# A change to a kernel

A Trainium2 kernel in Tile. Each change is traced through the code before it is run; then its result is given, and at the end why.

## The inputs

From the reference program:

~~~python
D_MODEL = 2048
BATCH = 1
SEQ = 512
DEPTH = 1
CHUNK = 64
FOX_HEADS = 8
FOX_HEAD_DIM = 128
FOX_WIDTH = FOX_HEADS * FOX_HEAD_DIM
Q_BLOCK = 128
FORGET_BIAS_INIT = 3.0
POOL_WINDOWS = (2, 4, 8, 16)
POOL_GROUPS = len(POOL_WINDOWS)
POOL_WIDTH = 1024
POOL_GROUP_DIM = POOL_WIDTH // POOL_GROUPS
N_BRANCHES = 2
IN_SPLITS = (
    FOX_WIDTH,
    2 * FOX_WIDTH,
    3 * FOX_WIDTH,
    3 * FOX_WIDTH + FOX_HEADS,
    3 * FOX_WIDTH + FOX_HEADS + POOL_WIDTH,
)
IN_COLS = 3 * FOX_WIDTH + FOX_HEADS + POOL_WIDTH + N_BRANCHES * D_MODEL
PEER_HEADS = 8
PEER_KEYS = 128
PEER_EXPERTS = PEER_KEYS * PEER_KEYS
PEER_QUERY_DIM = 256
PEER_HALF = PEER_QUERY_DIM // 2
PEER_TOPK = 16
PEER_TOKEN_BLOCK = 128
RMS_EPS = 1e-6
kernel_name = "hybrid_fox_pool_peer_block"
_drawn_inputs = setup_inputs
def setup_inputs(seed: int = 0) -> dict:
    key = jax.random.key(seed)
    ks = jax.random.split(key, 20)
    f32 = jnp.float32
    def nrm(k, shape, std):
        return jax.random.normal(k, shape, f32) * std
    return {
        "x": nrm(ks[0], (BATCH, SEQ, D_MODEL), 1.0),
        "norm1_g": 1.0 + nrm(ks[1], (DEPTH, D_MODEL), 0.02),
        "w_in": nrm(ks[2], (DEPTH, D_MODEL, IN_COLS), D_MODEL ** -0.5),
        "forget_bias": FORGET_BIAS_INIT + nrm(ks[3], (DEPTH, FOX_HEADS), 0.5),
        "q_norm_g": 1.0 + nrm(ks[4], (DEPTH, FOX_HEAD_DIM), 0.02),
        "k_norm_g": 1.0 + nrm(ks[5], (DEPTH, FOX_HEAD_DIM), 0.02),
        "pool_group_w": nrm(ks[6], (DEPTH, POOL_GROUPS, POOL_GROUP_DIM, POOL_GROUP_DIM),
                            POOL_GROUP_DIM ** -0.5),
        "pool_scale": 1.0 + nrm(ks[7], (DEPTH, POOL_WIDTH), 0.02),
        "w_branch_attn": nrm(ks[8], (DEPTH, FOX_WIDTH, D_MODEL), FOX_WIDTH ** -0.5),
        "w_branch_pool": nrm(ks[9], (DEPTH, POOL_WIDTH, D_MODEL), POOL_WIDTH ** -0.5),
        "w_out": nrm(ks[10], (DEPTH, D_MODEL, D_MODEL), D_MODEL ** -0.5),
        "norm2_g": 1.0 + nrm(ks[11], (DEPTH, D_MODEL), 0.02),
        "peer_w_query": nrm(ks[12], (DEPTH, D_MODEL, PEER_HEADS * PEER_QUERY_DIM), D_MODEL ** -0.5),
        "peer_sub_keys_1": nrm(ks[13], (DEPTH, PEER_HEADS, PEER_KEYS, PEER_HALF), PEER_HALF ** -0.5),
        "peer_sub_keys_2": nrm(ks[14], (DEPTH, PEER_HEADS, PEER_KEYS, PEER_HALF), PEER_HALF ** -0.5),
        "peer_expert_u": nrm(ks[15], (DEPTH, PEER_EXPERTS, D_MODEL), D_MODEL ** -0.5),
        "peer_expert_v": nrm(ks[16], (DEPTH, PEER_EXPERTS, D_MODEL), PEER_HEADS ** -0.5),
    }
def setup_inputs(seed=0):
    import zlib
    import numpy as np
    out = dict(_drawn_inputs(seed))
    spreads = {}
    factors = {'norm1_g': 2.707,
     'q_norm_g': 6.212,
     'k_norm_g': 5.889,
     'pool_scale': 9.072,
     'norm2_g': 8.0}
    for name, (base, spread) in spreads.items():
        noise = np.random.default_rng([zlib.crc32(name.encode()), seed]).standard_normal(out[name].shape)
        drawn = base * np.exp(spread * noise) if base else spread * noise
        out[name] = __import__('jax').numpy.asarray(drawn.astype(out[name].dtype))
    for name, factor in factors.items():
        out[name] = (out[name] * factor).astype(out[name].dtype)
    return out
~~~

## The kernel

This version passes the check below.

~~~python
import math
from contextlib import ExitStack
import numpy as np
import concourse.bacc as _bacc
import concourse.bass as bass
import concourse.tile as tile
from concourse import mybir
from concourse.bass_utils import run_bass_kernel_spmd
from concourse._compat import with_exitstack
F32 = mybir.dt.float32
F32R = mybir.dt.float32r
I32 = mybir.dt.int32
U32 = mybir.dt.uint32
BF16 = mybir.dt.bfloat16
AF = mybir.ActivationFunctionType
OP = mybir.AluOpType
AX = mybir.AxisListType
P = 128
S = 512
D = 2048
KD = D // P
H = 8
TK = 16
HK = H * TK
NTB = S // P
ND = 384
NDB = ND // P
TC = 32
NC = ND // TC
IG = 4
NIG = P // IG
LAG = 10
EPS = 1e-6
NEG = -3.0e38
WINDOWS = (2, 4, 8, 16)
LEAD = 8
@with_exitstack
def block_kernel(ctx, tc, a):
    nc = tc.nc
    ctx.enter_context(tc.manual_schedule())
    const = ctx.enter_context(tc.tile_pool(name="const", bufs=1))
    wraw = ctx.enter_context(tc.tile_pool(name="wraw", bufs=3))
    wsp = ctx.enter_context(tc.tile_pool(name="wsp", bufs=2))
    psm = ctx.enter_context(tc.tile_pool(name="psm", bufs=4, space=bass.MemoryType.PSUM))
    psx = ctx.enter_context(tc.tile_pool(name="psx", bufs=4, space=bass.MemoryType.PSUM))
    dram = ctx.enter_context(tc.tile_pool(name="dram", bufs=1, space=bass.MemoryType.DRAM))
    def lpool(name):
        es = ExitStack()
        return es, es.enter_context(tc.tile_pool(name=name, bufs=1, side="left", reuse_waits="tile"))
    def rpool(name):
        es = ExitStack()
        return es, es.enter_context(tc.tile_pool(name=name, bufs=1, side="right", reuse_waits="tile"))
    z_d = dram.tile([2 * KD, P, S], F32, name="z_d")
    ap_d = dram.tile([4, P, 4, S], F32, name="ap_d")
    x2_d = dram.tile([4, P, 4, S], F32, name="x2_d")
    x2t_d = dram.tile([P, D], F32, name="x2t_d")
    a_d = dram.tile([LAG, P, IG, ND], F32, name="a_d")
    g_d = dram.tile([NC, P, P, TC], F32, name="g_d")
    vsrc = a["v"].rearrange("(p e) d -> p e d", p=P)
    plan = []
    def flat(ap):
        return ap.rearrange("p j t -> p (j t)")
    order1 = [("g", 0), ("g", 1), ("pin", 0), ("pin", 1), ("pg", 0)] + [("pin", i) for i in range(2, 8)]
    gi = 2
    for h in range(H):
        order1 += [("q", h), ("k", h), ("v", h)] + [("g", gi + i) for i in range(3)]
        gi += 3
    order1 += [("g", i) for i in range(gi, 2 * KD)]
    src1 = dict(g="wgl", pin="wpin", q="wq", k="wk", v="wv")
    for kind, i in order1:
        plan.append((a["wpg"] if kind == "pg" else a[src1[kind]][i],
                     None if kind == "pg" else "dve" if len(plan) < 1 else "pool"))
    for i in range(KD):
        plan.append((a["wbr"][i], "pool" if i > 1 else "dve"))
        if i == 0:
            for c in (2, 3, 0):
                plan.append((flat(ap_d[c]), None))
    for i in range(KD):
        plan.append((a["wo"][i], "pool"))
    for i in range(KD):
        plan.append((a["wqu"][i], "pool"))
    seq = [("u", g) for g in range(LAG)]
    for g in range(LAG, NIG):
        seq += [("u", g), ("v", g)]
        if g - LAG < LAG:
            seq.append(("v", g - LAG))
    for n, (kind, g) in enumerate(seq):
        for i in range(4):
            eng = "pool" if i % 2 == 0 or n < LAG else "dve"
            if kind == "u":
                plan.append((a["uT"][g * IG + i], eng))
            else:
                plan.append((vsrc[:, g * IG:(g + 1) * IG, i * 512:(i + 1) * 512], eng))
    st = dict(load=0, split=0, use=0)
    raws, parts = {}, {}
    def ensure_load(n):
        while st["load"] <= min(n, len(plan) - 1):
            i = st["load"]
            raw = wraw.tile([P, D], F32, name="wraw")
            src = plan[i][0]
            if len(src.shape) == 3:
                nc.sync.dma_start(raw.rearrange("p (i d) -> p i d", i=IG), src)
            else:
                nc.sync.dma_start(raw, src)
            raws[i] = raw
            st["load"] += 1
    def ensure_split(n):
        while st["split"] <= min(n, len(plan) - 1):
            i = st["split"]
            st["split"] += 1
            eng = plan[i][1]
            if eng is None:
                n += 1
                continue
            ensure_load(i)
            raw = raws.pop(i)
            hi = wsp.tile([P, D], F32R, name="whi")
            nc.scalar.copy(hi, raw)
            lo = wsp.tile([P, D], F32R, name="wlo")
            (nc.gpsimd if eng == "pool" else nc.vector).tensor_tensor(
                lo, raw, hi.bitcast(F32), op=OP.subtract)
            parts[i] = (hi, lo)
    def next_w(ahead=1):
        n = st["use"]
        st["use"] += 1
        ensure_split(n)
        if ahead:
            ensure_load(n + 2)
            ensure_split(n + ahead)
        return parts.pop(n)
    def next_raw():
        n = st["use"]
        st["use"] += 1
        ensure_load(n)
        st["split"] = max(st["split"], n + 1)
        return raws.pop(n).rearrange("p (j t) -> p j t", j=4)
    gens = []
    def run_gens():
        for g in list(gens):
            try:
                next(g)
            except StopIteration:
                gens.remove(g)
    def mm3(ps, terms, first=True, last=True):
        n = len(terms)
        for i, (wh, wl, xh, xl) in enumerate(terms):
            nc.tensor.matmul(ps, lhsT=wh, rhs=xh, start=first and i == 0, stop=False)
            nc.tensor.matmul(ps, lhsT=wh, rhs=xl, start=False, stop=False)
            nc.tensor.matmul(ps, lhsT=wl, rhs=xh, start=False, stop=last and i == n - 1)
    def wterms(hi, lo, xh, xl, k0=0, n=KD, m=P):
        return [(hi[:, (k0 + k) * m:(k0 + k + 1) * m], lo[:, (k0 + k) * m:(k0 + k + 1) * m],
                 xh[:, k, :], xl[:, k, :]) for k in range(n)]
    def split(pool, src, shape, tag, **kw):
        hi = pool.tile(shape, F32R, name=tag + "h", **kw)
        nc.scalar.copy(hi, src)
        lo = pool.tile(shape, F32R, name=tag + "l", **kw)
        nc.vector.tensor_tensor(lo, src, hi.bitcast(F32), op=OP.subtract)
        return hi, lo
    def bank():
        return psx.tile([P, S], F32, name="psx")
    def acc_bank():
        return psm.tile([P, S], F32, name="psm")
    g1 = const.tile([P, KD], F32, name="g1")
    nc.scalar.dma_start(g1, a["g1"])
    es_h, ph = lpool("ph")
    hh = ph.tile([P, KD, S], F32R, name="hh")
    hl = ph.tile([P, KD, S], F32R, name="hl")
    es_0, p0 = rpool("p0")
    xr = []
    for c in range(4):
        t = p0.tile([P, 4, S], F32, name="x%d" % c)
        nc.sync.dma_start(t.rearrange("p j t -> p (j t)"), a["xT"][c])
        xr.append(t)
        if c == 0:
            ensure_load(0)
    ensure_load(2)
    for c in range(4):
        for j in range(4):
            k = 4 * c + j
            nc.scalar.activation(hh[:, k, :], xr[c][:, j, :], AF.Copy, scale=g1[:, k:k + 1])
            nc.vector.scalar_tensor_tensor(hl[:, k, :], xr[c][:, j, :], g1[:, k:k + 1],
                                           hh[:, k, :].bitcast(F32), op0=OP.mult, op1=OP.subtract)
        if c == 0:
            ensure_split(0)
    ensure_split(1)
    first_z = [acc_bank()]
    hi, lo = next_w(0)
    mm3(first_z[0], wterms(hi, lo, hh, hl))
    ensure_load(2)
    jp = p0.tile([P, P], I32, name="jp")
    nc.gpsimd.iota(jp, pattern=[[1, P]], base=0, channel_multiplier=-1)
    iot = const.tile([P, P], F32, name="iot")
    nc.gpsimd.iota(iot, pattern=[[1, P]], base=0, channel_multiplier=0,
                   allow_small_or_imprecise_dtypes=True)
    ident = const.tile([P, P], F32, name="ident")
    nc.vector.tensor_scalar(ident, jp, 0.0, None, op0=OP.is_equal)
    ones = const.tile([P, P], F32, name="ones")
    nc.vector.memset(ones, 1.0)
    epsc = const.tile([P, 1], F32, name="epsc")
    nc.vector.memset(epsc, EPS)
    rcnt = const.tile([P, 16], F32, name="rcnt")
    nc.vector.tensor_scalar(rcnt, iot[:, :16], 1.0, None, op0=OP.add)
    nc.vector.reciprocal(rcnt, rcnt)
    g2 = const.tile([P, KD], F32, name="g2")
    nc.scalar.dma_start(g2, a["g2"])
    psc = const.tile([P, 8], F32, name="psc")
    nc.scalar.dma_start(psc, a["psc"])
    qg = const.tile([P, 1], F32, name="qg")
    nc.scalar.dma_start(qg, a["qg"])
    nc.vector.tensor_scalar(qg, qg, float(np.float32(P ** -0.5)), None, op0=OP.mult)
    kg = const.tile([P, 1], F32, name="kg")
    nc.scalar.dma_start(kg, a["kg"])
    fb = const.tile([H, 1], F32, name="fb")
    nc.scalar.dma_start(fb, a["fb"])
    ssqx = const.tile([P, S + NTB], F32, name="ssq")
    ssq = ssqx[:, :S]
    sqs = []
    for c in range(4):
        t = p0.tile([P, 4, S], F32, name="s%d" % c, bufs=1) if c < 2 else xr[c]
        nc.scalar.activation(t, xr[c], AF.Square)
        sqs.append(t)
        if c == 1:
            nc.vector.tensor_tensor(sqs[0], sqs[0], sqs[1], op=OP.add)
    hi, lo = next_w()
    nc.vector.tensor_tensor(sqs[2], sqs[2], sqs[3], op=OP.add)
    nc.vector.tensor_tensor(sqs[0], sqs[0], sqs[2], op=OP.add)
    nc.vector.tensor_tensor(sqs[0][:, 0:2], sqs[0][:, 0:2], sqs[0][:, 2:4], op=OP.add)
    nc.vector.tensor_tensor(ssq, sqs[0][:, 0], sqs[0][:, 1], op=OP.add)
    es_0.close()
    first_z.append(acc_bank())
    mm3(first_z[1], wterms(hi, lo, hh, hl))
    es_1, p1 = rpool("p1")
    rstd = p1.tile([P, S], F32, name="rstd")
    jq = p1.tile([P, P], I32, name="jq")
    nc.gpsimd.iota(jq, pattern=[[1, P]], base=0, channel_multiplier=-1)
    mask = p1.tile([P, P], F32, name="mask")
    nc.vector.tensor_scalar(mask, jq, 0.0, 1.0e30, op0=OP.is_gt, op1=OP.mult)
    def rsqrt_of(out, tmp, ms, dst=None):
        nc.scalar.activation(out, ms, AF.Ln, bias=epsc[:, 0:1], scale=1.0)
        nc.scalar.activation(out, out, AF.Exp, scale=-0.5)
        nc.vector.tensor_tensor(tmp, out, out, op=OP.mult)
        nc.vector.scalar_tensor_tensor(tmp, ms, epsc[:, 0:1], tmp, op0=OP.add, op1=OP.mult)
        nc.vector.tensor_scalar(tmp, tmp, -0.5, 1.5, op0=OP.mult, op1=OP.add)
        nc.vector.tensor_tensor(out if dst is None else dst, out, tmp, op=OP.mult)
    def mean_bcast(sq, n, ms):
        ps = bank()
        nc.tensor.matmul(ps, lhsT=ones, rhs=sq, start=True, stop=True)
        nc.scalar.activation(ms, ps, AF.Copy, scale=1.0 / n)
    def input_norm():
        mean_bcast(ssq, D, ssq)
        t = p1.tile([P, S], F32, name="sc", bufs=4)
        rsqrt_of(rstd, t, ssq)
    def scaled(ps, tag, bufs):
        t = p1.tile([P, S], F32, name=tag, bufs=bufs)
        nc.vector.tensor_tensor(t, ps, rstd, op=OP.mult)
        return t
    def gate(i, ps):
        z = scaled(ps, "zg", 2)
        if i == 2 * KD - 1:
            nc.sync.dma_start(z_d[i], z)
        else:
            gens.append(gate_out(i, z))
    def gate_out(i, z):
        nc.sync.dma_start(z_d[i], z)
        yield
    mixes = {}
    def pool_in(i, ps):
        g, kc = divmod(i, 2)
        w = WINDOWS[g]
        raw = scaled(ps, "qkv", 3)
        cur, step = raw, 1
        while step < w:
            nxt = p1.tile([P, S], F32, name="sc", bufs=4)
            nc.scalar.copy(nxt[:, :step], cur[:, :step])
            nc.vector.tensor_tensor(nxt[:, step:], cur[:, step:], cur[:, :S - step], op=OP.add)
            cur, step = nxt, 2 * step
        m = p1.tile([P, S], F32, name="sc", bufs=4)
        nc.vector.scalar_tensor_tensor(m[:, w:], cur[:, w:], 1.0 / w, raw[:, w:],
                                       op0=OP.mult, op1=OP.subtract)
        nc.vector.tensor_tensor(m[:, :w], cur[:, :w], rcnt[:, :w], op=OP.mult)
        nc.vector.tensor_tensor(m[:, :w], m[:, :w], raw[:, :w], op=OP.subtract)
        mixes[i] = split(p1, m, [P, S], "n%d" % kc, bufs=2)
        if kc == 1:
            gens.append(pool_group(g))
    def pool_group(g):
        yield
        for dt in range(2):
            ps = bank()
            terms = []
            for kc in range(2):
                o = (2 * g + kc) * 256 + dt * P
                terms.append((pgh[:, o:o + P], pgl[:, o:o + P]) + mixes[2 * g + kc])
            mm3(ps, terms)
            ob = p1.tile([P, S], F32, name="ob", bufs=2)
            i = 2 * g + dt
            nc.scalar.activation(ob, ps, AF.Copy, scale=psc[:, i:i + 1])
            nc.scalar.dma_start(ap_d[2 + i // 4, :, i % 4, :], ob)
    input_norm()
    for i in range(2):
        gate(i, first_z[i])
    cT = p1.tile([P, NTB, H], F32, name="cT")
    cc = p1.tile([H, S], F32, name="cc")
    fraw = p1.tile([P, KD * H], F32, name="fraw")
    nc.gpsimd.dma_start(fraw, a["wfl"])
    fhi, flo = split(p1, fraw, [P, KD * H], "fw")
    def forget(ps):
        z = p1.tile([H, S], F32, name="sc", bufs=4)
        nc.vector.tensor_tensor(z, ps[:H], rstd[:H], op=OP.mult)
        nc.vector.tensor_scalar(z, z, fb[:, 0:1], None, op0=OP.add)
        e = p1.tile([H, S], F32, name="sc", bufs=4)
        nc.scalar.activation(e, z, AF.Abs)
        nc.scalar.activation(e, e, AF.Exp, scale=-1.0)
        u = p1.tile([H, S], F32, name="sc", bufs=4)
        nc.vector.tensor_scalar(u, e, 1.0, None, op0=OP.add)
        l = p1.tile([H, S], F32, name="sc", bufs=4)
        nc.scalar.activation(l, u, AF.Ln)
        nc.vector.tensor_scalar(u, u, -1.0, None, op0=OP.add)
        nc.vector.tensor_tensor(e, e, u, op=OP.subtract)
        nc.vector.tensor_tensor(l, l, e, op=OP.add)
        nc.vector.scalar_tensor_tensor(z, z, 0.0, l, op0=OP.min, op1=OP.subtract)
        nc.vector.memset(u, 1.0)
        nc.vector.tensor_tensor_scan(cc, u, z, 0.0, op0=OP.mult, op1=OP.add)
        gens.append(forget_t())
    def forget_t():
        yield
        pt = bank()
        for b in range(NTB):
            nc.tensor.transpose(pt[:, b * H:(b + 1) * H], cc[:, b * P:(b + 1) * P], ident[:H, :H])
        nc.scalar.copy(cT, pt[:, :NTB * H].rearrange("p (b h) -> p b h", h=H))
    OFF = [0, 512, 896, 1152]
    SOFF = [0, 128, 384, 768]
    qk = {}
    def qk_in(h, ps, which):
        raw = scaled(ps, "qkv", 3)
        sq = p1.tile([P, S], F32, name="sq", bufs=2)
        nc.scalar.activation(sq, raw, AF.Square)
        gens.append(qk_norm(h, raw, sq, which))
    def qk_norm(h, raw, sq, which):
        yield
        ms = p1.tile([P, S], F32, name="ms")
        mean_bcast(sq, P, ms)
        r = p1.tile([P, S], F32, name="sc", bufs=4)
        t = p1.tile([P, S], F32, name="sc", bufs=4)
        rsqrt_of(r, t, ms)
        nc.vector.scalar_tensor_tensor(t, raw, (kg if which else qg)[:, 0:1], r,
                                       op0=OP.mult, op1=OP.mult)
        qk[h, which] = split(p1, t, [P, S], "n%d" % which, bufs=2)
    def attend(h, v):
        yield
        pv = bank()
        for b in range(NTB):
            nc.tensor.transpose(pv[:, b * P:(b + 1) * P], v[:, b * P:(b + 1) * P], ident)
        vh, vl = split(p1, pv, [P, S], "v")
        pc = bank()
        nc.tensor.matmul(pc, lhsT=ident[:H, h:h + 1].to_broadcast([H, P]), rhs=cc,
                         start=True, stop=True)
        ck = p1.tile([P, S], F32, name="ck")
        nc.scalar.copy(ck, pc)
        yield
        qh, ql = qk.pop((h, 0))
        kh, kl = qk.pop((h, 1))
        pr = p1.tile([P, 1280], F32, name="pr")
        sm = p1.tile([P, NTB, 2], F32, name="sm", bufs=2)
        for b in range(NTB):
            n = (b + 1) * P
            pss = bank()
            mm3(pss[:, :n], [(qh[:, b * P:n], ql[:, b * P:n], kh[:, :n], kl[:, :n])])
            ng = pr[:, SOFF[b]:SOFF[b] + n]
            nc.vector.scalar_tensor_tensor(ng, ck[:, :n], cT[:, b, h:h + 1], pss[:, :n],
                                           op0=OP.subtract, op1=OP.subtract)
            nc.vector.tensor_tensor(ng[:, b * P:n], ng[:, b * P:n], mask, op=OP.add)
            nc.vector.tensor_reduce(sm[:, b, 0:1], ng, axis=AX.X, op=OP.min)
            nc.scalar.activation(ng, ng, AF.Exp, bias=sm[:, b, 0:1], scale=-1.0,
                                 accum_out=sm[:, b, 1:2])
        for b in range(NTB):
            n = (b + 1) * P
            ng = pr[:, SOFF[b]:SOFF[b] + n]
            nc.vector.reciprocal(sm[:, b, 1:2], sm[:, b, 1:2])
            nc.vector.tensor_scalar(ng, ng, sm[:, b, 1:2], None, op0=OP.mult)
        yield
        PH = p1.tile([P, 1280], F32R, name="PH")
        PL = p1.tile([P, 1280], F32R, name="PL")
        for kb in range(NTB):
            pt = bank()
            n = S - kb * P
            for b in range(kb, NTB):
                o = SOFF[b] + kb * P
                nc.tensor.transpose(pt[:, (b - kb) * P:(b - kb + 1) * P], pr[:, o:o + P], ident)
            o = OFF[kb]
            nc.scalar.copy(PH[:, o:o + n], pt[:, :n])
            nc.vector.tensor_tensor(PL[:, o:o + n], pt[:, :n], PH[:, o:o + n].bitcast(F32),
                                    op=OP.subtract)
        yield
        pa = bank()
        for kb in range(NTB):
            o, n = OFF[kb], S - kb * P
            mm3(pa[:, kb * P:], [(vh[:, kb * P:(kb + 1) * P], vl[:, kb * P:(kb + 1) * P],
                                  PH[:, o:o + n], PL[:, o:o + n])],
                first=kb == 0, last=kb == NTB - 1)
        ob = p1.tile([P, S], F32, name="ob", bufs=2)
        nc.scalar.copy(ob, pa)
        nc.scalar.dma_start(ap_d[h // 4, :, h % 4, :], ob)
    for n, (kind, i) in enumerate(order1):
        if n < 2:
            continue
        if kind == "pg":
            raw = next_raw().rearrange("p j t -> p (j t)")
            pgh = p1.tile([P, D], F32R, name="PH")
            nc.scalar.copy(pgh, raw)
            pgl = p1.tile([P, D], F32R, name="PL")
            nc.gpsimd.tensor_tensor(pgl, raw, pgh.bitcast(F32), op=OP.subtract)
            continue
        hi, lo = next_w()
        run_gens()
        if n == len(order1) - 1:
            ensure_load(st["use"] + 3)
        ps = acc_bank()
        mm3(ps, wterms(hi, lo, hh, hl))
        if kind == "g":
            gate(i, ps)
        elif kind == "pin":
            pool_in(i, ps)
            if i == 7:
                run_gens()
                ps = acc_bank()
                mm3(ps[:H], wterms(fhi, flo, hh, hl, m=H))
                forget(ps)
        elif kind == "v":
            gens.append(attend(i, scaled(ps, "qkv", 3)))
        else:
            qk_in(i, ps, 0 if kind == "q" else 1)
    run_gens()
    assert not gens
    es_1.close()
    es_h.close()
    es_m, pm = rpool("pm")
    es_ap, pap = lpool("pap")
    es_2, p2 = lpool("p2")
    mh = pm.tile([P, KD, S], F32R, name="mh")
    ml = pm.tile([P, KD, S], F32R, name="ml")
    aph = pap.tile([P, KD, S], F32R, name="aph")
    apl = pap.tile([P, KD, S], F32R, name="apl")
    def gates_in(cb):
        ga = p2.tile([P, S], F32, name="ga", bufs=2)
        nc.sync.dma_start(ga, z_d[cb])
        gb = p2.tile([P, S], F32, name="gb", bufs=2)
        nc.sync.dma_start(gb, z_d[KD + cb])
        return ga, gb
    apr = p2.tile([P, 4, S], F32, name="apr")
    nc.sync.dma_start(apr, ap_d[1])
    wb0 = next_w(0)
    for c in (2, 3, 0, 1):
        rv = next_raw() if c != 1 else apr
        for j in range(4):
            k = 4 * c + j
            nc.scalar.copy(aph[:, k, :], rv[:, j, :])
            nc.vector.tensor_tensor(apl[:, k, :], rv[:, j, :], aph[:, k, :].bitcast(F32),
                                    op=OP.subtract)
        ensure_load(st["use"] + 2)
    gn = gates_in(0)
    for cb in range(KD):
        hi, lo = next_w() if cb else wb0
        if cb == 0:
            ensure_split(st["use"])
        ga, gb = gn
        nc.scalar.activation(ga, ga, AF.Sigmoid)
        nc.scalar.activation(gb, gb, AF.Sigmoid)
        if cb + 1 < KD:
            gn = gates_in(cb + 1)
        pb = acc_bank()
        mm3(pb, wterms(hi, lo, aph[:, 8:], apl[:, 8:], k0=8, n=8))
        pa = acc_bank()
        mm3(pa, wterms(hi, lo, aph, apl, k0=0, n=8))
        nc.vector.tensor_tensor(gb, gb, pb, op=OP.mult)
        nc.vector.tensor_tensor(ga, ga, pa, op=OP.mult)
        nc.vector.tensor_tensor(ga, ga, gb, op=OP.add)
        nc.scalar.copy(mh[:, cb, :], ga)
        nc.vector.tensor_tensor(ml[:, cb, :], ga, mh[:, cb, :].bitcast(F32), op=OP.subtract)
    es_2.close()
    es_ap.close()
    es_x, px = lpool("px")
    es_3, p3 = lpool("p3")
    nh = px.tile([P, KD, S], F32R, name="nh")
    nl = px.tile([P, KD, S], F32R, name="nl")
    ssq2 = ssqx
    def x_in(dt):
        t = p3.tile([P, S], F32, name="xr", bufs=4)
        nc.sync.dma_start(t, a["xT"][dt // 4].rearrange("p (j t) -> p j t", j=4)[:, dt % 4, :])
        return t
    tb = [None]
    def token_major(dt, xr):
        yield
        if dt % 4 == 0:
            tb[0] = bank()
        nc.tensor.transpose(tb[0][:, dt % 4 * P:(dt % 4 + 1) * P], xr[:, ND:], ident)
        if dt % 4 == 3:
            t = p3.tile([P, S], F32, name="xt")
            nc.scalar.copy(t, tb[0])
            nc.scalar.dma_start(x2t_d[:, (dt - 3) * P:(dt + 1) * P], t)
    xn = x_in(0)
    for dt in range(KD):
        hi, lo = next_w()
        run_gens()
        xr = xn
        if dt + 1 < KD:
            xn = x_in(dt + 1)
        ps = acc_bank()
        mm3(ps, wterms(hi, lo, mh, ml))
        nc.vector.tensor_tensor(xr, xr, ps, op=OP.add)
        nc.scalar.activation(nh[:, dt, :], xr, AF.Copy, scale=g2[:, dt:dt + 1])
        nc.vector.scalar_tensor_tensor(nl[:, dt, :], xr, g2[:, dt:dt + 1],
                                       nh[:, dt, :].bitcast(F32), op0=OP.mult, op1=OP.subtract)
        if dt == 0:
            nc.scalar.activation(ssq, xr, AF.Square)
        else:
            sq = p3.tile([P, S], F32, name="sq3", bufs=2)
            nc.scalar.activation(sq, xr, AF.Square)
            nc.vector.tensor_tensor(ssq, ssq, sq, op=OP.add)
        nc.scalar.dma_start(x2_d[dt // 4, :, dt % 4, :], xr)
        gens.append(token_major(dt, xr))
    hi, lo = next_w()
    first_q = acc_bank()
    mm3(first_q, wterms(hi, lo, nh, nl))
    run_gens()
    run_gens()
    assert not gens
    es_3.close()
    es_m.close()
    es_n, pn = rpool("pn")
    es_4, p4 = rpool("p4")
    xnh = pn.tile([P, KD, ND], F32R, name="xnh")
    xnl = pn.tile([P, KD, ND], F32R, name="xnl")
    rs2 = ssq2
    rst = ssq2[:, S:]
    def second_norm():
        pt = bank()
        for b in range(NTB):
            nc.tensor.matmul(pt[:, b:b + 1], lhsT=ssq2[:, b * P:(b + 1) * P], rhs=ones[:, 0:1],
                             start=True, stop=True)
        pb = bank()
        nc.tensor.matmul(pb, lhsT=ones, rhs=ssq2[:, :S], start=True, stop=True)
        nc.scalar.activation(ssq2[:, S:], pt[:, :NTB], AF.Copy, scale=1.0 / D)
        nc.scalar.activation(ssq2[:, :S], pb, AF.Copy, scale=1.0 / D)
        t = p4.tile([P, S + NTB], F32, name="eqn")
        y = p4.tile([P, S + NTB], F32, name="eqm")
        rsqrt_of(y, t, ssq2, rs2)
    tops = p4.tile([P, NTB, HK], F32, name="tops")
    sel1 = p4.tile([P, NTB, HK], F32, name="sel1")
    sel2 = p4.tile([P, NTB, HK], F32, name="sel2")
    def topk16(jobs):
        for vals, idx, src in jobs:
            nc.vector.max(out=vals[:, 0:8], in_=src)
        for vals, idx, src in jobs:
            nc.vector.max_index(out=idx[:, 0:8], in_max=vals[:, 0:8], in_values=src)
        for vals, idx, src in jobs:
            nc.vector.match_replace(out=src, in_to_replace=vals[:, 0:8], in_values=src,
                                    imm_value=NEG)
        for vals, idx, src in jobs:
            nc.vector.max(out=vals[:, 8:16], in_=src)
        for vals, idx, src in jobs:
            nc.vector.max_index(out=idx[:, 8:16], in_max=vals[:, 8:16], in_values=src)
    def norm_gen():
        xts = {}
        def load(k):
            xts[k] = p4.tile([P, ND], F32, name="xt", bufs=4)
            nc.sync.dma_start(xts[k], x2_d[k // 4, :, k % 4, :ND])
        def mul(k):
            nc.gpsimd.tensor_tensor(xts[k], xts[k], rs2[:, :ND], op=OP.mult)
        def part(k):
            nc.scalar.activation(xts[k], xts[k], AF.Copy, scale=g2[:, k:k + 1])
            nc.scalar.copy(xnh[:, k, :], xts[k])
            nc.gpsimd.tensor_tensor(xnl[:, k, :], xts[k], xnh[:, k, :].bitcast(F32),
                                    op=OP.subtract)
        done, muls = [0, 0], 0
        for c in range(KD - 1):
            while done[1] < muls:
                part(done[1])
                done[1] += 1
            while muls < done[0]:
                mul(muls)
                muls += 1
            for _ in range(2 if c in (0, 4, 8) else 1):
                if done[0] < KD:
                    load(done[0])
                    done[0] += 1
            yield
        assert done[1] == KD
    def retrieve(h, q2, kk):
        yield
        ss = []
        for half in range(2):
            pss = bank()
            for b in range(NTB):
                nc.tensor.matmul(pss[:, b * P:(b + 1) * P], lhsT=q2[half][:, b * P:(b + 1) * P],
                                 rhs=kk[:, half, :], start=True, stop=True)
            sc = p4.tile([P, S], F32, name="s%d" % half, bufs=2)
            for b in range(NTB):
                nc.scalar.activation(sc[:, b * P:(b + 1) * P], pss[:, b * P:(b + 1) * P], AF.Copy,
                                     scale=rst[:, b:b + 1])
            ss.append(sc)
        pos = p4.tile([P, NTB, TK], U32, name="pos")
        ix = [p4.tile([P, NTB, TK], U32, name="ix%d" % i) for i in range(2)]
        prev = None
        for b in range(NTB + 1):
            jobs = []
            if prev is not None:
                cf = p4.tile([P, TK * TK], F32, name="cf")
                nc.vector.tensor_tensor(cf.rearrange("p (a b) -> p a b", a=TK),
                                        prev[0][:, :, None].to_broadcast([P, TK, TK]),
                                        prev[1][:, None, :].to_broadcast([P, TK, TK]), op=OP.add)
                jobs.append((tops[:, b - 1, h * TK:(h + 1) * TK], pos[:, b - 1, :], cf))
            if b < NTB:
                prev = []
                for half in range(2):
                    v = p4.tile([P, TK], F32, name="v%d" % half, bufs=2)
                    jobs.append((v, ix[half][:, b, :], ss[half][:, b * P:(b + 1) * P]))
                    prev.append(v)
            topk16(jobs)
            if b == 1:
                yield
        pf = pos.rearrange("p b k -> p (b k)")
        eqs = []
        for i, (op, v) in enumerate(((OP.logical_shift_right, 4), (OP.bitwise_and, 15))):
            pi = p4.tile([P, NTB * TK], U32, name="pi%d" % i)
            nc.vector.tensor_scalar(pi, pf, v, None, op0=op)
            eq = p4.tile([P, NTB * TK, TK], BF16, name="eq%s" % "nm"[i])
            eqs.append(eq)
            nc.vector.tensor_tensor(eq, pi[:, :, None].to_broadcast([P, NTB * TK, TK]),
                                    iot[:, None, :TK].to_broadcast([P, NTB * TK, TK]),
                                    op=OP.is_equal)
        for i, eq in enumerate(eqs):
            e4 = eq.rearrange("p (b k) j -> p b k j", b=NTB)
            nc.vector.tensor_tensor(e4, e4, ix[i][:, :, None, :].to_broadcast([P, NTB, TK, TK]),
                                    op=OP.mult)
        for dst, eq in zip((sel1, sel2), eqs):
            nc.vector.tensor_reduce(dst[:, :, h * TK:(h + 1) * TK],
                                    eq.rearrange("p (b k) j -> p b k j", b=NTB), axis=AX.X, op=OP.add)
    for h in range(H):
        kk = p4.tile([P, 2, P], F32, name="kk", bufs=2)
        nc.sync.dma_start(kk, a["keys"][h])
        q2 = []
        for half in range(2):
            if h == 0 and half == 0:
                ps = first_q
            else:
                hi, lo = next_w()
                run_gens()
                ps = acc_bank()
                mm3(ps, wterms(hi, lo, nh, nl))
                if h == 0:
                    second_norm()
                    gens.append(norm_gen())
                    run_gens()
            q = p4.tile([P, S], F32, name="qa", bufs=3)
            nc.scalar.copy(q, ps)
            q2.append(q)
        gens.append(retrieve(h, q2, kk))
    es_x.close()
    es_r, prow = lpool("prow")
    gidx = prow.tile([P, HK], I32, name="gidx")
    ggat = prow.tile([P, HK], F32, name="ggat")
    gact = prow.tile([P, HK], F32, name="gact")
    tok = prow.tile([P, D], F32, name="tok")
    nc.sync.dma_start(tok, x2t_d)
    g2b = prow.tile([P, D], F32, name="row", bufs=2)
    nc.sync.dma_start(g2b, a["g2r"].to_broadcast([P, D]))
    es_5, p5 = lpool("p5")
    idT = []
    def finish_topk():
        mx = p4.tile([P, NTB * H], F32, name="mx")
        t3 = tops.rearrange("p b (h k) -> p (b h) k", k=TK)
        nc.vector.tensor_copy(mx, t3[:, :, 0])
        nc.vector.tensor_tensor(t3, t3, mx[:, :, None].to_broadcast([P, NTB * H, TK]),
                                op=OP.subtract)
        yield
        yield
        yield
        nc.scalar.activation(t3, t3, AF.Exp)
        yield
        nc.vector.tensor_reduce(mx, t3, axis=AX.X, op=OP.add)
        nc.vector.reciprocal(mx, mx)
        nc.vector.tensor_tensor(t3, t3, mx[:, :, None].to_broadcast([P, NTB * H, TK]), op=OP.mult)
        nc.vector.tensor_copy(ggat, tops[:, NDB, :])
        ef = p4.tile([P, HK], F32, name="ef")
        nc.vector.scalar_tensor_tensor(ef, sel1[:, NDB, :], float(P), sel2[:, NDB, :],
                                       op0=OP.mult, op1=OP.add)
        nc.vector.tensor_copy(gidx, ef)
    def transpose_ids():
        for nm, src in (("i1T", sel1), ("i2T", sel2), ("gT", tops)):
            t = p5.tile([P, ND], F32, name=nm)
            pt = bank()
            for b in range(NDB):
                nc.tensor.transpose(pt[:, b * P:(b + 1) * P], src[:, b, :], ident)
            nc.scalar.copy(t, pt[:, :ND])
            idT.append(t)
    QS = 4
    def gate_gen():
        while len(gens) > 1:
            yield
        nc.vector.scalar_tensor_tensor(tok, tok, rst[:, NDB:NDB + 1], g2b, op0=OP.mult, op1=OP.mult)
        yield from finish_topk()
        yield
        yield
        transpose_ids()
        es_4.close()
        es_g, pstg = rpool("pstg")
        yield
        i1T, i2T, gT = idT
        stg = None
        todo = []
        for q in range(ND // 4 + QS):
            if q < ND // 4:
                t0 = 4 * q
                o1 = p5.tile([P, 4, P], F32, name="o1", bufs=QS)
                if q % 2 == 0:
                    for j in range(4):
                        nc.scalar.activation(o1[:, j, :], iot, AF.Abs, scale=-1.0,
                                             bias=i1T[:, t0 + j:t0 + j + 1])
                    nc.scalar.activation(o1, o1, AF.Relu, scale=-1.0, bias=ones[:, 0:1])
                else:
                    nc.vector.tensor_tensor(o1, iot[:, None, :].to_broadcast([P, 4, P]),
                                            i1T[:, t0:t0 + 4, None].to_broadcast([P, 4, P]),
                                            op=OP.is_equal)
                o2 = p5.tile([P, 4, P], F32, name="o2", bufs=QS)
                for j in range(4):
                    t = t0 + j
                    nc.vector.tensor_scalar(o2[:, j, :], iot, i2T[:, t:t + 1], gT[:, t:t + 1],
                                            op0=OP.is_equal, op1=OP.mult)
                todo.append((q, o1, o2))
            if q % QS == QS - 1:
                yield
                for qq, o1, o2 in todo:
                    if qq % (TC // 4) == 0:
                        stg = pstg.tile([P, P, TC], F32, name="stg", bufs=2)
                    pg = bank()
                    for j in range(4):
                        nc.tensor.matmul(pg[:, j * P:(j + 1) * P], lhsT=o1[:, j, :],
                                         rhs=o2[:, j, :], start=True, stop=True)
                    r = 4 * (qq % (TC // 4))
                    nc.scalar.copy(stg[:, :, r:r + 4].rearrange("p i t -> p t i"),
                                   pg.rearrange("p (t i) -> p t i", t=4))
                    if r + 4 == TC:
                        nc.scalar.dma_start(g_d[qq * 4 // TC], stg)
                todo = []
        es_g.close()
    row = dict(n=0, steps=0, live=[])
    NROW = 2 * HK
    NSTEP = 2 * P - LEAD - 4
    def row_use():
        n, r = row["live"].pop(0)
        j = n % HK
        if n < HK:
            nc.vector.scalar_tensor_tensor(r, r, 1.0, tok, op0=OP.mult, op1=OP.mult,
                                           accum_out=gact[:, j:j + 1])
            if n == HK - 1:
                nc.scalar.activation(gact, gact, AF.Gelu_apprx_tanh)
                nc.vector.tensor_tensor(gact, gact, ggat, op=OP.mult)
                nc.sync.dma_start(tok, x2t_d)
        else:
            nc.vector.scalar_tensor_tensor(tok, r, gact[:, j:j + 1], tok, op0=OP.mult, op1=OP.add)
            if n == NROW - 1:
                nc.sync.dma_start(a["yg"], tok)
    def row_load():
        n = row["n"]
        row["n"] += 1
        j = n % HK
        r = prow.tile([P, D], F32, name="row", bufs=2)
        nc.gpsimd.indirect_dma_start(out=r, out_offset=None, in_=a["u"] if n < HK else a["v"],
                                     in_offset=bass.IndirectOffsetOnAxis(ap=gidx[:, j:j + 1], axis=0))
        row["live"].append((n, r))
    def rows_load():
        row["steps"] += 1
        want = min(NROW, -(-(row["steps"] - LEAD) * NROW // NSTEP))
        while row["n"] < want:
            if len(row["live"]) == 2:
                row_use()
            row_load()
    def rows_use():
        while len(row["live"]) > 1 or (row["live"] and row["n"] == NROW):
            row_use()
    def u_tile(g, i, at):
        rows_load()
        hi, lo = next_w()
        run_gens()
        rows_use()
        ps = acc_bank()
        mm3(ps[:, :ND], wterms(hi, lo, xnh, xnl))
        nc.scalar.activation(at, ps[:, :ND], AF.Gelu_apprx_tanh)
    gens.append(gate_gen())
    for g in range(LAG):
        for i in range(IG):
            at = p5.tile([P, ND], F32, name="as", bufs=2)
            u_tile(g, i, at)
            nc.scalar.dma_start(a_d[g, :, i, :], at)
    while gens:
        run_gens()
    es_5.close()
    es_6, p6 = lpool("p6")
    es_7, p7 = rpool("p7")
    acc = p6.tile([P, KD, ND], F32, name="acc")
    for q in range(4):
        nc.scalar.dma_start(acc[:, 4 * q:4 * q + 4, :], x2_d[q][:, :, :ND])
    def g_in(g):
        gt = p7.tile([P, NC, IG, TC], F32, name="gt", bufs=2)
        nc.sync.dma_start(gt.rearrange("p c i t -> p c (i t)"),
                          g_d[:, :, g * IG:(g + 1) * IG, :].rearrange("c p i t -> p c (i t)"))
        return gt
    def h_tiles():
        return (p6.tile([P, IG, ND], F32R, name="h5h", bufs=2),
                p6.tile([P, IG, ND], F32R, name="h5l", bufs=2))
    def h_make(i, at, gt, hp):
        nc.vector.tensor_tensor(at.rearrange("p (c t) -> p c t", t=TC),
                                at.rearrange("p (c t) -> p c t", t=TC), gt[:, :, i, :],
                                op=OP.mult)
        nc.scalar.copy(hp[0][:, i, :], at)
        nc.vector.tensor_tensor(hp[1][:, i, :], at, hp[0][:, i, :].bitcast(F32), op=OP.subtract)
    def h_later(i, at, gt, hp):
        h_make(i, at, gt, hp)
        yield
    def v_tile(g, s, hp, first, last):
        rows_load()
        hi, lo = next_w()
        run_gens()
        rows_use()
        terms = [[(hi[:, i * 512 + j * P:i * 512 + (j + 1) * P],
                   lo[:, i * 512 + j * P:i * 512 + (j + 1) * P],
                   hp[0][:, i, :], hp[1][:, i, :]) for i in range(IG)] for j in range(4)]
        if s == 0:
            pss = [bank() for _ in range(4)]
            for i in range(IG):
                for j in range(4):
                    mm3(pss[j][:, :ND], [terms[j][i]], first=i == 0, last=i == IG - 1)
        else:
            pss = []
            for j in range(4):
                ps = acc_bank()
                mm3(ps[:, :ND], terms[j])
                pss.append(ps)
        for j in range(4):
            dt = 4 * s + j
            nc.vector.tensor_tensor(acc[:, dt, :], acc[:, dt, :], pss[j][:, :ND], op=OP.add)
        if last:
            nc.sync.dma_start(a["yd"][:, 4 * s:4 * s + 4, :], acc[:, 4 * s:4 * s + 4, :])
    gts = {}
    tail = seq[LAG:]
    def prefetch(n):
        if n < len(tail):
            kind, g = tail[n]
            if kind == "u" or g < LAG:
                gts[g] = g_in(g)
    prefetch(0)
    hps = {}
    sps = {}
    def spilled(g, i):
        at = p7.tile([P, ND], F32, name="sp", bufs=2)
        nc.sync.dma_start(at, a_d[g, :, i, :])
        sps[g, i] = at
    for n, (kind, g) in enumerate(tail):
        if kind == "u":
            hps[g] = h_tiles()
            for i in range(IG):
                at = p7.tile([P, ND], F32, name="at", bufs=3)
                u_tile(g, i, at)
                if i < IG - 1:
                    gens.append(h_later(i, at, gts[g], hps[g]))
                else:
                    h_make(i, at, gts[g], hps[g])
        else:
            nxt = tail[n + 1] if n + 1 < len(tail) else None
            spill = nxt is not None and nxt[0] == "v"
            prefetch(n + 1)
            if spill:
                hps[nxt[1]] = h_tiles()
                spilled(nxt[1], 0)
            for s in range(4):
                if spill and s > 0:
                    gens.append(h_later(s - 1, sps.pop((nxt[1], s - 1)), gts[nxt[1]], hps[nxt[1]]))
                if spill and s < 3:
                    spilled(nxt[1], s + 1)
                v_tile(g, s, hps[g], True, n == len(tail) - 1)
            if spill:
                h_make(3, sps.pop((nxt[1], 3)), gts[nxt[1]], hps[nxt[1]])
    while row["live"]:
        row_use()
    assert row["n"] == NROW
    es_7.close()
    es_6.close()
    es_r.close()
    es_n.close()
_SHAPES = dict(
    xT=(4, P, 4 * S), g1=(P, KD), g2=(P, KD), g2r=(1, D), psc=(P, 8), qg=(P, 1), kg=(P, 1), fb=(H, 1),
    wq=(H, P, D), wk=(H, P, D), wv=(H, P, D), wfl=(P, KD * H), wpin=(8, P, D),
    wgl=(2 * KD, P, D), wpg=(P, D), wbr=(KD, P, D), wo=(KD, P, D), wqu=(KD, P, D),
    keys=(H, P, 2, P), uT=(P, P, D), u=(P * P, D), v=(P * P, D))
def build():
    nc = _bacc.Bacc("TRN2", target_bir_lowering=False, num_devices=1)
    aps = {n: nc.dram_tensor(n, s, F32, kind="ExternalInput").ap() for n, s in _SHAPES.items()}
    aps["yd"] = nc.dram_tensor("yd", (P, KD, ND), F32, kind="ExternalOutput").ap()
    aps["yg"] = nc.dram_tensor("yg", (P, D), F32, kind="ExternalOutput").ap()
    with tile.TileContext(nc) as tc:
        block_kernel(tc, aps)
    return nc
def _cols(w):
    k, n = w.shape
    return np.ascontiguousarray(
        w.reshape(k // P, P, n // P, P).transpose(2, 1, 0, 3).reshape(n // P, P, k))
def layout(x, norm1_g, w_in, forget_bias, q_norm_g, k_norm_g, pool_group_w, pool_scale,
           w_branch_attn, w_branch_pool, w_out, norm2_g, peer_w_query, peer_sub_keys_1,
           peer_sub_keys_2, peer_expert_u, peer_expert_v):
    con = np.ascontiguousarray
    wi = w_in[0]
    u = peer_expert_u[0]
    return dict(
        xT=con(x[0].T.reshape(4, 4, P, S).transpose(0, 2, 1, 3).reshape(4, P, 4 * S)),
        g1=con(norm1_g[0].reshape(KD, P).T), g2=con(norm2_g[0].reshape(KD, P).T),
        g2r=con(norm2_g[0].reshape(1, D)), psc=con(pool_scale[0].reshape(8, P).T), qg=con(q_norm_g[0].reshape(P, 1)),
        kg=con(k_norm_g[0].reshape(P, 1)), fb=con(forget_bias[0].reshape(H, 1)),
        wq=_cols(wi[:, :1024]), wk=_cols(wi[:, 1024:2048]), wv=_cols(wi[:, 2048:3072]),
        wfl=con(wi[:, 3072:3080].reshape(KD, P, H).transpose(1, 0, 2).reshape(P, KD * H)),
        wpin=_cols(wi[:, 3080:4104]), wgl=_cols(wi[:, 4104:8200]),
        wpg=con(pool_group_w[0].reshape(4, 2, P, 256).transpose(2, 0, 1, 3).reshape(P, D)),
        wbr=_cols(np.concatenate([w_branch_attn[0], w_branch_pool[0]], 0)),
        wo=_cols(w_out[0]), wqu=_cols(peer_w_query[0]),
        keys=con(np.stack([peer_sub_keys_1[0].transpose(0, 2, 1),
                           peer_sub_keys_2[0].transpose(0, 2, 1)], 2)),
        uT=con(u.reshape(P, P, KD, P).transpose(1, 3, 2, 0).reshape(P, P, D)),
        u=con(u), v=con(peer_expert_v[0]))
def kernel(**inputs):
    arrays = layout(**{k: np.asarray(v) for k, v in inputs.items()})
    r = run_bass_kernel_spmd(build(), [arrays], core_ids=[0]).results[0]
    yd = np.asarray(r["yd"]).transpose(1, 0, 2).reshape(D, ND).T
    return np.ascontiguousarray(np.concatenate([yd, np.asarray(r["yg"])], 0)[None])
~~~

## The check

Each version is built for the chip and then run in the instruction-level simulator with its race detector on. The run must end, and the outputs must be finite and agree with the reference within bounds. A version can fail by a data race, a semaphore race, a deadlock, NaN or inf, wrong values, a read of memory that it has not written, or a refusal by the build. The simulator fills memory that was never written with NaN and refuses most reads of bytes that still belong to an earlier tile. Tile gives a tile its slot at its first write; tiles of one tag take their slots in the order in which the code first writes them, while other ready work may be reordered; a deadlock over slots is found when the kernel is built.

## Change 1, to the kernel above

~~~diff
--- before.py
+++ after.py
@@ -29,7 +29,7 @@
 NC = ND // TC
 IG = 4
 NIG = P // IG
-LAG = 10
+LAG = 11
 EPS = 1e-6
 NEG = -3.0e38
 WINDOWS = (2, 4, 8, 16)
@@ -167,21 +167,19 @@
     hl = ph.tile([P, KD, S], F32R, name="hl")
     es_0, p0 = rpool("p0")
     xr = []
+    ensure_load(0)
     for c in range(4):
         t = p0.tile([P, 4, S], F32, name="x%d" % c)
         nc.sync.dma_start(t.rearrange("p j t -> p (j t)"), a["xT"][c])
         xr.append(t)
-        if c == 0:
-            ensure_load(0)
     ensure_load(2)
+    ensure_split(0)
     for c in range(4):
         for j in range(4):
             k = 4 * c + j
             nc.scalar.activation(hh[:, k, :], xr[c][:, j, :], AF.Copy, scale=g1[:, k:k + 1])
             nc.vector.scalar_tensor_tensor(hl[:, k, :], xr[c][:, j, :], g1[:, k:k + 1],
                                            hh[:, k, :].bitcast(F32), op0=OP.mult, op1=OP.subtract)
-        if c == 0:
-            ensure_split(0)
     ensure_split(1)
     first_z = [acc_bank()]
     hi, lo = next_w(0)
@@ -454,8 +452,8 @@
         for j in range(4):
             k = 4 * c + j
             nc.scalar.copy(aph[:, k, :], rv[:, j, :])
-            nc.vector.tensor_tensor(apl[:, k, :], rv[:, j, :], aph[:, k, :].bitcast(F32),
-                                    op=OP.subtract)
+            (nc.vector if c != 1 else nc.gpsimd).tensor_tensor(
+                apl[:, k, :], rv[:, j, :], aph[:, k, :].bitcast(F32), op=OP.subtract)
         ensure_load(st["use"] + 2)
     gn = gates_in(0)
     for cb in range(KD):
@@ -672,9 +670,8 @@
         nc.vector.tensor_copy(mx, t3[:, :, 0])
         nc.vector.tensor_tensor(t3, t3, mx[:, :, None].to_broadcast([P, NTB * H, TK]),
                                 op=OP.subtract)
-        yield
-        yield
-        yield
+        for _ in range(5):
+            yield
         nc.scalar.activation(t3, t3, AF.Exp)
         yield
         nc.vector.tensor_reduce(mx, t3, axis=AX.X, op=OP.add)
@@ -798,8 +795,6 @@
     es_6, p6 = lpool("p6")
     es_7, p7 = rpool("p7")
     acc = p6.tile([P, KD, ND], F32, name="acc")
-    for q in range(4):
-        nc.scalar.dma_start(acc[:, 4 * q:4 * q + 4, :], x2_d[q][:, :, :ND])
     def g_in(g):
         gt = p7.tile([P, NC, IG, TC], F32, name="gt", bufs=2)
         nc.sync.dma_start(gt.rearrange("p c i t -> p c (i t)"),
@@ -839,8 +834,8 @@
         for j in range(4):
             dt = 4 * s + j
             nc.vector.tensor_tensor(acc[:, dt, :], acc[:, dt, :], pss[j][:, :ND], op=OP.add)
-        if last:
-            nc.sync.dma_start(a["yd"][:, 4 * s:4 * s + 4, :], acc[:, 4 * s:4 * s + 4, :])
+            if last and j % 2 == 1:
+                nc.sync.dma_start(a["yd"][:, dt - 1:dt + 1, :], acc[:, dt - 1:dt + 1, :])
     gts = {}
     tail = seq[LAG:]
     def prefetch(n):
@@ -856,6 +851,9 @@
         nc.sync.dma_start(at, a_d[g, :, i, :])
         sps[g, i] = at
     for n, (kind, g) in enumerate(tail):
+        if n == 1:
+            for q in range(4):
+                nc.sync.dma_start(acc[:, 4 * q:4 * q + 4, :], x2_d[q][:, :, :ND])
         if kind == "u":
             hps[g] = h_tiles()
             for i in range(IG):
~~~

### Trace

1. The hunks in order.
 - `LAG` 10 to 11: `seq`, `tail`, the split engine in `plan`, the shape of `a_d`, the length of the first u loop, the spill count.
 - Start: `ensure_load(0)` goes before the x loads and `ensure_split(0)` before the first h pieces (tags wraw, whi, wlo; sync, scalar, vector queues).
 - `apl` for c = 1 is computed on GpSimd.
 - `finish_topk`: three bare yields before the Exp become five; touches when `tops`, `mx`, `ggat`, `ef`, `gidx` are written.
 - The `acc` load leaves the scalar queue for the sync queue, issued at n == 1 of the tail.
 - The `yd` store is cut into pairs of dt.

2. LAG and the plan. `seq` holds u0..u10, then for g = 11..31: u g, v g, and v(g-11) while g-11 < 11, thus v0..v10 at g = 11..21. That is 32 u entries and 21 + 11 = 32 v entries. `tail = seq[11:]` starts with u11, v11, v0, u12; the consumer walks the same list, and the first loop takes `range(LAG)` groups of 4, so weights match. The last entry is v31, since 20 is not below 11. `prefetch(0)` loads gate group 11; v11 prefetches v0 (0 < 11), v0 prefetches u12, v21 prefetches v10, v10 prefetches u22. Each `gts[g]` exists before use. `a_d` has 11 groups and indices 0..10 are written and read. This closes.

3. Start hunk. Does the early load or split jam a slot? wraw has 3 buffers: entries 0, 1, 2 are loaded by `ensure_load(2)`. `ensure_split(0)` pops raw 0 and writes whi/wlo number 0 from scalar and vector ("dve" as `len(plan) < 1`). It depends only on the weight DMA, which the sync queue issues ahead of x. `ensure_split(1)` takes the second whi/wlo. `next_w(0)` then finds `parts[0]`. No slot is asked for a third time before the matmuls of `first_z[0]`. Closes.

4. `apl` on GpSimd. Operands are `apr` (SBUF, loaded by DMA), `aph[:, k, :].bitcast(F32)` and `apl`, all SBUF, k = 4..7. The Trainium skill's page on PSUM forbids GpSimd only PSUM operands; none is here. The form, float32r out with fp32 in, matches the pool split of weights. The reader is the matmul of cb = 0 with k < 8, a cross-engine dependency that Tile tracks. Closes.

5. `finish_topk`. The question is whether `gidx` is still written, in code order, before its first reader. The reader is `row_load`: `IndirectOffsetOnAxis(ap=gidx[:, j:j + 1], axis=0)`. The writer is the last line of `finish_topk`: `nc.vector.tensor_copy(gidx, ef)`. Both are placed by the u_tile sequence: `rows_load()`, then `next_w()`, then `run_gens()`.

6. State of `gens` at the first u_tile. `norm_gen` is advanced once at h = 0, then 14 times for h = 1..7, so 15 advances; its loop has 15 yields, so advance 16 ends it. `retrieve(6)` was appended after h = 6 and advanced at both halves of h = 7 (its first yield, then the one at b == 1). `retrieve(7)` is appended after h = 7 and not advanced. Then `gate_gen` is appended. List: norm, retrieve6, retrieve7, gate.

7. The `run_gens` calls of the u_tiles, R1, R2 and so on:
 - R1: norm ends, retrieve6 ends, retrieve7 reaches its first yield; gate sees two entries and yields.
 - R2: retrieve7 reaches the b == 1 yield; gate sees two and yields.
 - R3: retrieve7 ends and is removed; gate comes later in the copied list, sees `len(gens)` = 1, issues the `tok` scaling, `mx` and the subtraction, and stops at bare yield 1.
 - R4, R5, R6, R7: bare yields 2, 3, 4, 5.
 - R8: Exp, then the following yield.
 - R9: reduce, reciprocal, multiply, `ggat`, `ef`, `gidx`.
 With three bare yields, Exp was at R6 and `gidx` at R7.

8. The first reader. `row["steps"]` rises by one per u_tile. `want = min(NROW, -(-(steps - LEAD) * NROW // NSTEP))`, with NROW = 256, LEAD = 8, NSTEP = 256 - 8 - 4 = 244. Steps 1..7 give negative or zero values; step 8 gives 0; step 9 gives -(-256 // 244) = 2. So u_tile 9 calls `row_load` twice, reading `gidx[:, 0:1]` and `gidx[:, 1:2]`. This is in `rows_load()`, which stands before the `run_gens()` of the same u_tile, that is, before R9.

9. Therefore the code issues the two gathers of step 9 before any instruction that writes `gidx`. With the former count the write at R7 came two tiles ahead; four bare yields would have put it at R8, still ahead; five put it at R9, just behind. Is there any other write of `gidx`? `gidx = prow.tile([P, HK], I32, name="gidx")` is followed by no memset and no DMA. Tile derives dependencies from code order, so the later copy becomes a write after a read and cannot supply the gather's data. The gather reads offsets that nothing has written. Used as int32 row numbers, such bytes would also point outside the 16384 rows of `a["u"]`.

10. Does the same step read anything else too early? After the loads, R9 runs and `rows_use()` then consumes row 0 with `tok`, scaled at R3. `ggat` is needed only at n = 127. Only `gidx` is early.

11. Rest of `gate_gen`: after R9 come one yield at R10, transposes at R11, then 25 yields to about R36, inside 44 u_tiles, and `while gens` drains any remainder. Closes.

12. `acc` load. At n = 0 only u11 runs, which touches no `acc`. At n == 1 the four DMAs stand before the v11 branch, whose `v_tile` first reads `acc[:, dt, :]`. Quarters 0..3 cover dt 0..15 and `x2_d` was written long before. The sync queue's earlier weight loads wait on splits and matmuls that do not need `acc`, so no cycle appears.

13. `yd` store. At j = 1 and 3 the ranges are dt-1..dt: 4s, 4s+1 and 4s+2, 4s+3, after both adds in code order. Every dt is stored once. Closes.

14. Weighing: all hunks but one hold. The two added yields move the first write of `gidx` behind the first indirect gather in code order; this is fixed by the Python trace and not dependent on the schedule. It is expected to be reported as a read of never-written memory, whether at build of the dependency or in the simulator; a builder refusal or an out-of-range index is the less likely naming of the same fault.

Verdict before the run: it reads memory that it has not written, or goes out of bounds (chance of passing: 2 in 100).

### Result

The version read memory that it had not written, or went out of bounds.

~~~text
RuntimeError: Attempt to read data for sbuf tensor gidx_9195 (id: 919) accessed memory that's potentially conflicting with
  - nh_6361 (line 481, id: 603)
~~~

## Trying a fix

Step 9 found this fault: `gidx_9195` (id 919) is read by the first gather before its copy at R9. The bytes still belong to `nh_6361` (line 481, id 603), whose pool `px` closed before `prow` opened, so the refusal names that tile. The write must come by R8.

~~~diff
--- before.py
+++ after.py
@@ -671,5 +671,5 @@
         nc.vector.tensor_tensor(t3, t3, mx[:, :, None].to_broadcast([P, NTB * H, TK]),
                                 op=OP.subtract)
-        for _ in range(5):
+        for _ in range(4):
             yield
         nc.scalar.activation(t3, t3, AF.Exp)
~~~

Four bare yields put Exp at R7 and the `gidx` copy at R8; step 8 wants 0 rows, and step 9 wants 2, so both gathers follow the copy. One added yield remains, and `LEAD` stays 8. The margin is a single tile, which suffices in code order. The later `acc` load, the longer `LAG` and the split `yd` store ran behind the first fault and could still hide another, but their traces close. Chance of passing: 90 in 100.

The patched version passed the check.

The pass confirms that the patch cures the fault: both gathers of step 9 now follow the copy in code order, though the patched version was not run on a chip. It gives up one of the two added yields and leaves a margin of one tile. Raising `LEAD` to 9 instead would keep all five yields and start the gathers at step 10; that was not tried. The other hunks passed together, none tested alone.

## Why change 1 failed

The rule is that Tile derives dependencies from code order: outside a run-time loop, a wait that Tile derives can order a gather only behind a write that stands ahead of it, and no such wait can supply one that stands later. The rule comes from how Tile reads the code, and the message agrees with it. Before the change, three bare yields put the copy two tiles ahead of the first gathers. A chip would be harmed too: the gather would take leftover float32r bits as row numbers, giving wrong rows or addresses outside `a["u"]` (not run).

The trace in hindsight. Steps 7 to 9 decided it, and recounted they hold. The doubt left open in step 14, how the fault would be named, is settled by the message: a conflict with bytes of an earlier tile, not a builder refusal or an out-of-range index. The other hunks (`LAG`, the start order, `apl` on GpSimd, the `acc` and `yd` transfers) also stand in the patched version, which passed, so together they hold in the simulator. No step rested on left-out lines.

To carry over. When yields are added to a generator that produces an index tile, count the driver calls up to its write and compare that with the call in which the first gather is issued, noting whether the gather comes before or after the generator runs within one call.
